# A change to a kernel

A Trainium2 kernel in Tile. Each change is traced through the code before it is run; then its result is given, and at the end why.

## The inputs

From the reference program:

~~~python
D_MODEL = 1024
BATCH = 1
SEQ = 512
DEPTH = 2
GRID_W = 64
HEAD_DIM = 64
Q_BLOCK = 128
ROPE_THETA = 10000.0
EPS = 1e-6
A_HEADS = 8
A_KV_HEADS = 2
B_HEADS = 8
B_Q_RANK = 384
B_KV_RANK = 256
B_NOPE = 64
B_ROPE = 32
B_V = 64
C_HEADS = 16
C_WIN_ROWS = 8
C_WIN_COLS = 16
D_FF = 4 * D_MODEL
A_Q = A_HEADS * HEAD_DIM
A_KV = A_KV_HEADS * HEAD_DIM
EVEN_SPLITS = (A_Q, A_Q + A_KV, A_Q + 2 * A_KV, A_Q + 2 * A_KV + B_Q_RANK,
               A_Q + 2 * A_KV + B_Q_RANK + B_KV_RANK)
EVEN_IN = A_Q + 2 * A_KV + B_Q_RANK + B_KV_RANK + B_ROPE
MIX_WIDTH = A_HEADS * HEAD_DIM + B_HEADS * B_V
C_WIDTH = C_HEADS * HEAD_DIM
N_EVEN = (DEPTH + 1) // 2
N_ODD = DEPTH // 2
kernel_name = "hybrid_gqa_mla_natten_encoder"
_drawn_inputs = setup_inputs
def setup_inputs(seed: int = 0) -> dict:
    key = jax.random.key(seed)
    ks = jax.random.split(key, 20)
    def w(k, shape, fan_in):
        return jax.random.normal(k, shape, jnp.float32) * (fan_in ** -0.5)
    def gain(k, shape):
        return 1.0 + 0.05 * jax.random.normal(k, shape, jnp.float32)
    return {
        "x": jax.random.normal(ks[0], (BATCH, SEQ, D_MODEL), jnp.float32),
        "norm_mix": gain(ks[1], (DEPTH, D_MODEL)),
        "ev_w_in": w(ks[2], (N_EVEN, D_MODEL, EVEN_IN), D_MODEL),
        "ev_a_q_norm": gain(ks[3], (N_EVEN, HEAD_DIM)),
        "ev_a_k_norm": gain(ks[4], (N_EVEN, HEAD_DIM)),
        "ev_b_q_norm": gain(ks[5], (N_EVEN, B_Q_RANK)),
        "ev_b_w_uq": w(ks[6], (N_EVEN, B_Q_RANK, B_HEADS * (B_NOPE + B_ROPE)), B_Q_RANK),
        "ev_b_kv_norm": gain(ks[7], (N_EVEN, B_KV_RANK)),
        "ev_b_w_ukv": w(ks[8], (N_EVEN, B_KV_RANK, B_HEADS * (B_NOPE + B_V)), B_KV_RANK),
        "ev_w_out": w(ks[9], (N_EVEN, MIX_WIDTH, D_MODEL), MIX_WIDTH),
        "od_w_qkv": w(ks[10], (N_ODD, D_MODEL, 3 * C_WIDTH), D_MODEL),
        "od_rpb": 0.1 * jax.random.normal(ks[11], (N_ODD, C_HEADS, 2 * C_WIN_ROWS - 1, 2 * C_WIN_COLS - 1), jnp.float32),
        "od_w_out": w(ks[12], (N_ODD, C_WIDTH, D_MODEL), C_WIDTH),
        "norm_ffn": gain(ks[13], (DEPTH, D_MODEL)),
        "ffn_w_up": w(ks[14], (DEPTH, D_MODEL, D_FF), D_MODEL),
        "ffn_w_down": w(ks[15], (DEPTH, D_FF, D_MODEL), D_FF),
        "final_norm": gain(ks[16], (D_MODEL,)),
    }
def setup_inputs(seed=0):
    import zlib
    import numpy as np
    out = dict(_drawn_inputs(seed))
    spreads = {}
    factors = {'norm_mix': 3.628,
     'ev_a_q_norm': 8.0,
     'ev_a_k_norm': 8.0,
     'ev_b_q_norm': 8.0,
     'ev_b_kv_norm': 8.0,
     'od_rpb': 7.032}
    for name, (base, spread) in spreads.items():
        noise = np.random.default_rng([zlib.crc32(name.encode()), seed]).standard_normal(out[name].shape)
        drawn = base * np.exp(spread * noise) if base else spread * noise
        out[name] = __import__('jax').numpy.asarray(drawn.astype(out[name].dtype))
    for name, factor in factors.items():
        out[name] = (out[name] * factor).astype(out[name].dtype)
    return out
~~~

## The kernel

This version passes the check below. Parts that the changes do not touch are left out, as marked.

~~~python
import math
from contextlib import ExitStack
import concourse.bass as bass
import concourse.tile as tile
from concourse import mybir
from concourse._compat import with_exitstack
F32 = mybir.dt.float32
F32R = mybir.dt.float32r
I32 = mybir.dt.int32
AF = mybir.ActivationFunctionType
ALU = mybir.AluOpType
AX = mybir.AxisListType
PSUM = bass.MemoryType.PSUM
S = 512
D = 1024
P = 128
KD = D // P
FF = 4 * D
EPS = 1e-6
NEG = -1e30
NSLOT = 30
ROWS = 8
COLS = 64
C_ID, C_I1, C_I2, C_ROPE = 0, 128, 178, 182
N_CST = C_ROPE + 4 * S
def f32(ap):
    return ap.bitcast(F32)
@with_exitstack
def encoder_kernel(ctx: ExitStack, tc: tile.TileContext, ins, out, dbg=None):
    nc = tc.nc
    PE, ACT, DVE, POOL, SP = nc.tensor, nc.scalar, nc.vector, nc.gpsimd, nc.sync
    big = ctx.enter_context(tc.tile_pool(name="big", bufs=1))
    wp = ctx.enter_context(tc.tile_pool(name="wp", bufs=3))
    scp = ctx.enter_context(tc.tile_pool(name="scp", bufs=6))
    pp = ctx.enter_context(tc.tile_pool(name="pp", bufs=4))
    tp = ctx.enter_context(tc.tile_pool(name="tp", bufs=6))
    ps = ctx.enter_context(tc.tile_pool(name="ps", bufs=1, space=PSUM))
    dr = ctx.enter_context(tc.tile_pool(name="dr", bufs=1, space=bass.MemoryType.DRAM))
    free = list(range(NSLOT))
    def take(n=1):
        assert len(free) >= n, "out of slots"
        got = [free.pop(0) for _ in range(n)]
        return got
    def give(*slots):
        free.extend(slots)
    cnt = [0]
    def nm(s):
        cnt[0] += 1
        return f"{s}_{cnt[0]}"
    class Slot:
        def __init__(self, dt=F32R):
            self.i = take()[0]
            self.t = big.tile([P, 1024], dt, tag=f"a{self.i}", name=nm("a"))
        def pair(self):
            return self.t.rearrange("p (a b) -> p a b", a=2)
        def free(self):
            give(self.i)
    def bank(tag, bufs):
        return ps.tile([P, 512], F32, tag=tag, bufs=bufs, name=nm(tag))
    def mmb():
        return bank("mm", 4)
    def sbk():
        return bank("s", 1)
    def stb():
        return bank("t", 2)
    def ob():
        return bank("o", 1)
    def scratch(dt=F32):
        return scp.tile([P, 512], dt, tag="sc", name=nm("sc"))
    def tiny(n, dt=F32):
        return tp.tile([P, n], dt, tag=f"ti{n}", name=nm("ti"))
    def keep(shape, dt, name):
        return big.tile(shape, dt, tag=name, name=name)
    cst = keep([P, C_ROPE], F32, "cst")
    ident = cst[:, C_ID : C_ID + P]
    hT = keep([P, KD, S], F32, "hT")
# ... lines 77 to 92 left out
    for half in range(2):
# ... lines 94 to 98 left out
    def gmix(l, k):
        return gT[:, 8 * l + k : 8 * l + k + 1]
    def gffn(l, k):
        return gT[:, 16 + 8 * l + k : 17 + 8 * l + k]
    def gfin(k):
        return gT[:, 32 + k : 33 + k]
# ... lines 105 to 107 left out
        DVE.tensor_scalar(yi, v.bitcast(I32), 1, None, op0=ALU.logical_shift_right)
# ... lines 109 to 111 left out
        for _ in range(3):
# ... lines 113 to 119 left out
    def chunk(parts, nk, ncol, heads=None):
        raw = wp.tile([P, 1024], F32, tag="raw", name=nm("raw"))
        r3 = raw[:, 0 : nk * ncol].rearrange("p (k n) -> p k n", k=nk)
        for lo, n, src in parts:
            SP.dma_start(r3[:, :, lo : lo + n], src)
        hi = wp.tile([P, 1024], F32R, tag="whi", name=nm("whi"))
        lo_ = wp.tile([P, 1024], F32R, tag="wlo", name=nm("wlo"))
        m = nk * ncol
        v = lambda t: t[:, 0:m].rearrange("p (k n) -> p k n", k=nk)
        if heads is None:
            ACT.activation(hi[:, 0:m], raw[:, 0:m], AF.Copy)
            DVE.tensor_tensor(lo_[:, 0:m], raw[:, 0:m], f32(hi[:, 0:m]), op=ALU.subtract)
        else:
            na, nb = heads
            hn = ncol // (na + nb)
            r4 = r3.rearrange("p k (h e) -> p k h e", h=hn)
            for e0, n, o in ((0, na, 0), (na, nb, hn * na)):
                z = [v(t)[:, :, o : o + hn * n].rearrange("p k (h e) -> p k h e", h=hn) for t in (hi, lo_)]
                src = r4[:, :, :, e0 : e0 + n]
                ACT.activation(z[0], src, AF.Copy)
                DVE.tensor_tensor(z[1], src, f32(z[0]), op=ALU.subtract)
        return v(hi), v(lo_)
    def rows(w, k0, nk):
        return w[k0 * P : (k0 + nk) * P, :].rearrange("(k p) n -> p k n", p=P)
    flip = [0]
    def group(alt):
        flip[0] ^= 1
        if alt and flip[0]:
            return [sbk(), stb(), stb(), ob()]
        return [mmb() for _ in range(4)]
    def dense(w, xk, col0, ncols, evac, kstep=2, k0=0, alt=False):
        mt = [(o, min(P, ncols - o)) for o in range(0, ncols, P)]
        banks = group(alt) if len(mt) == 4 else [mmb() for _ in mt]
        nk = len(xk)
        for kk in range(0, nk, kstep):
            n = min(kstep, nk - kk)
            hi, lo = chunk([(0, ncols, rows(w, k0 + kk, n)[:, :, col0 : col0 + ncols])], n, ncols)
            for k in range(n):
                x = xk[kk + k]
                for b, (o, m) in zip(banks, mt):
                    mm3(b[0:m, :], hi[:, k, o : o + m], lo[:, k, o : o + m], x[:, 0, :], x[:, 1, :],
                        kk + k == 0, kk + k == nk - 1)
        for j, (b, (o, m)) in enumerate(zip(banks, mt)):
            evac(j, b[0:m, :])
    def mm3(o, wh, wl, xh, xl, first, last):
        PE.matmul(o, wh, xh, start=first, stop=False)
        PE.matmul(o, wh, xl, start=False, stop=False)
        PE.matmul(o, wl, xh, start=False, stop=last)
    def split_g(src, g, dst):
        ACT.activation(dst[:, 0, :], src, AF.Copy, scale=g)
        DVE.scalar_tensor_tensor(dst[:, 1, :], src, g, f32(dst[:, 0, :]), op0=ALU.mult, op1=ALU.subtract)
    def natural(ap):
        return ap.rearrange("p (c r) -> p r c", r=ROWS)
    def sumsq_acc(k, acc, nat=False):
        sq = acc if k == 0 else scratch()
        if nat:
            ACT.activation(sq.rearrange("p (r c) -> p r c", r=ROWS), natural(hT[:, k, :]), AF.Square)
        else:
            ACT.activation(sq, hT[:, k, :], AF.Square)
        if k:
            POOL.tensor_tensor(acc, acc, sq, op=ALU.add)
    def compact_r(acc):
        b = stb()
        for i in range(4):
            PE.matmul(b[:, i : i + 1], acc[:, i * P : (i + 1) * P], ones[:, 0:1], start=True, stop=True)
        v = tiny(4)
        DVE.tensor_scalar(v, b[:, 0:4], 1.0 / D, EPS, op0=ALU.mult, op1=ALU.add)
        return rsqrt(v, 4)
    def bcast_cols(col_ap, nparts, bk):
        for i in range(4):
            PE.transpose(bk[0:nparts, i * P : (i + 1) * P], col_ap(i), ident)
    X = [Slot() for _ in range(KD)]
# ... lines 192 to 204 left out
    for s_ in xq:
# ... lines 206 to 210 left out
    rpA, rpB = Slot(F32), Slot(F32)
    for j, s_ in enumerate((rpA, rpB)):
        SP.dma_start(s_.t, ins["cst"][:, C_ROPE + 2 * S * j : C_ROPE + 2 * S * (j + 1)])
    (cosA, sinA), (cosB, sinB) = ((s_.t[:, 0:S], s_.t[:, S:]) for s_ in (rpA, rpB))
    XP = [s_.pair() for s_ in X]
    w_in = ins["ev_w_in"][0]
    sw16 = [q ^ 16 for q in range(32)]
    sw8 = [q ^ 8 for q in range(32)]
    def rope(src, cos, sin, mask, n=P):
        sh = scratch()
        DVE.stream_shuffle(sh[0:n, :], src[0:n, :], mask)
        c = scratch()
        POOL.tensor_tensor(c[0:n, :], src[0:n, :], cos[0:n, :], op=ALU.mult)
        DVE.tensor_tensor(sh[0:n, :], sh[0:n, :], sin[0:n, :], op=ALU.mult)
        DVE.tensor_tensor(c[0:n, :], c[0:n, :], sh[0:n, :], op=ALU.add)
        return c
    def stats_to_tok(bk, n, name):
        st = scratch()
        ACT.activation(st[0:n, :], bk[0:n, :], AF.Copy)
        tb = stb()
        for i in range(4):
            PE.transpose(tb[:, i * n : (i + 1) * n], st[0:n, i * P : (i + 1) * P], ident[0:n, 0:n])
        v = keep([P, 4 * n], F32, name)
        v3 = v.rearrange("p (i n) -> p i n", i=4)
        DVE.tensor_tensor(v3, tb[:, 0 : 4 * n].rearrange("p (i n) -> p i n", i=4),
                          r0sq.unsqueeze(2).to_broadcast([P, 4, n]), op=ALU.mult)
        DVE.tensor_scalar(v, v, 1.0, EPS, op0=ALU.mult, op1=ALU.add)
        y = rsqrt(v, 4 * n)
        DVE.tensor_tensor(v3, y.rearrange("p (i n) -> p i n", i=4),
                          r0.unsqueeze(2).to_broadcast([P, 4, n]), op=ALU.mult)
        return v3
    QA = [Slot() for _ in range(4)]
    st1 = ob()
    def stat(src, idx, total, lhs, bk, n):
        sq = scratch()
        ACT.activation(sq, src, AF.Square)
        PE.matmul(bk[0:n, :], lhs, sq, start=idx == 0, stop=idx == total - 1)
    def ind1(t):
        return cst[:, C_I1 + 10 * t : C_I1 + 10 * t + 10]
    def ind2(t):
        return cst[:, C_I2 + 2 * t : C_I2 + 2 * t + 2]
    def ev_q(t, b):
        stat(b, t, 5, ind1(t), st1, 10)
        qg = scratch()
        ACT.activation(qg, b, AF.Copy, scale=gT[:, 45:46])
        rt = rope(qg, cosA, sinA, sw16)
        q = QA[t].pair()
        for e in range(2):
            a, z = 64 * e, 64 * (1 - e)
            ACT.activation(q[a : a + 64, e, :], rt[a : a + 64, :], AF.Copy)
            DVE.tensor_tensor(q[z : z + 64, e, :], rt[a : a + 64, :], f32(q[a : a + 64, e, :]), op=ALU.subtract)
    dense(w_in, XP, 0, 512, ev_q)
    r0 = keep([P, 4], F32, "r0")
    r0sq = keep([P, 4], F32, "r0sq")
    DVE.tensor_copy(r0, compact_r(acc))
    DVE.tensor_tensor(r0sq, r0, r0, op=ALU.mult)
    KA = [Slot() for _ in range(2)]
    VA = Slot()
    VAv = VA.t.rearrange("p (i v e) -> p i v e", i=4, v=2)
    cqS = [Slot() for _ in range(3)]
    ckS = [Slot() for _ in range(2)]
    hold = {}
    def ev_ka(b):
        stat(b, 4, 5, ind1(4), st1, 10)
        kg = scratch()
        ACT.activation(kg, b, AF.Copy, scale=gT[:, 46:47])
# ... lines 277 to 281 left out
        bk = stb()
# ... lines 283 to 287 left out
        DVE.tensor_tensor(kn, krot, bk, op=ALU.mult)
# ... lines 289 to 294 left out
    def ev_va(b):
        vs = scratch()
        ACT.activation(vs, b, AF.Copy)
        tb = stb()
        for i in range(4):
            PE.transpose(tb[:, i * P : (i + 1) * P], vs[:, i * P : (i + 1) * P], ident)
        for i in range(4):
            src = tb[:, i * P : (i + 1) * P].rearrange("p (v e) -> p v e", v=2)
            ACT.activation(VAv[:, i, :, 0:64], src, AF.Copy, scale=r0[:, i : i + 1])
            DVE.scalar_tensor_tensor(VAv[:, i, :, 64:128], src, r0[:, i : i + 1], f32(VAv[:, i, :, 0:64]),
                                     op0=ALU.mult, op1=ALU.subtract)
    def ev_cq(t, b):
        stat2(t, b)
        split_g(b, gT[:, 40 + t : 41 + t], cqS[t].pair())
    def ev_ckv(t, b):
        stat2(3 + t, b)
        split_g(b, gT[:, 43 + t : 44 + t], ckS[t].pair())
    sqs = {}
    def stat2(t, b):
# ... lines 314 to 320 left out
        if t in (2, 4):
            if t == 2:
                sqs["bk"] = stb()
            PE.matmul(sqs["bk"][0:2, :], ind2(0 if t == 2 else 1), sq.t[:, 0:512], start=t == 2, stop=t == 4)
            sq.free()
    def ev_g1(j, b):
        if j == 0:
            ev_ka(b)
        elif j == 1:
            ev_va(b)
        else:
            ev_cq(j - 2, b)
    dense(w_in, XP, 512, 512, ev_g1)
    rpA.free()
    PTS = {}
    def attn_head(passes, scale, V, vlhs, pair_tile, odd):
        o = ob()
        for half in range(2):
            pth, ptl = Slot(), Slot()
            h3 = pth.t.rearrange("p (k q) -> p k q", k=4)
            l3 = ptl.t.rearrange("p (k q) -> p k q", k=4)
            for u in range(2):
                i = 2 * half + u
                s = sbk()
                pl = passes(i)
                for n, (lh, rh) in enumerate(pl):
                    PE.matmul(s, lh, rh, start=n == 0, stop=n == len(pl) - 1)
                t = tiny(4)
                p = pp.tile([P, 512], F32, tag="p", name=nm("p"))
                DVE.tensor_tensor_reduce(p, s, zeros.to_broadcast([P, S]), op0=ALU.add, op1=ALU.min, scale=scale(i),
                                         scalar=3e38, accum_out=t[:, 1:2])
                ACT.activation(p, p, AF.Exp, bias=t[:, 1:2], scale=-1.0, accum_out=t[:, 2:3])
                DVE.reciprocal(t[:, 3:4], t[:, 2:3])
                POOL.tensor_scalar(p, p, t[:, 3:4], 1.0, op0=ALU.mult, op1=ALU.mult)
                tb = stb()
                for k in range(4):
                    PE.transpose(tb[:, k * P : (k + 1) * P], p[:, k * P : (k + 1) * P], ident)
                t3 = tb.rearrange("p (k q) -> p k q", k=4)
                ACT.activation(h3[:, :, u * P : (u + 1) * P], t3, AF.Copy)
                DVE.tensor_tensor(l3[:, :, u * P : (u + 1) * P], t3, f32(h3[:, :, u * P : (u + 1) * P]),
                                  op=ALU.subtract)
            for k in range(4):
                for n, m3 in enumerate((h3, l3)):
                    PE.matmul(o[:, 256 * half : 256 * half + 256], vlhs(k), m3[:, k, :],
                              start=k == 0 and n == 0, stop=k == 3 and n == 1, skip_group_check=True)
            pth.free()
            ptl.free()
        fold_o(o, pair_tile, odd)
    def fold_o(o, pair_tile, odd):
        c = scratch()
        ACT.activation(c[0:64, :], o[64:128, :], AF.Copy)
        a = 64 * odd
        DVE.tensor_tensor(pair_tile[a : a + 64, :], o[0:64, :], c[0:64, :], op=ALU.add)
    def split(src, dst):
        ACT.activation(dst[:, 0, :], src, AF.Copy)
        DVE.tensor_tensor(dst[:, 1, :], src, f32(dst[:, 0, :]), op=ALU.subtract)
    O = []
    scA = hold["scA"]
    for t in range(4):
        pt = scratch()
        for e in range(2):
            h = 2 * t + e
            kv = h // 4
            q, k = QA[t].pair(), KA[kv].pair()
            attn_head(
                lambda i, q=q, k=k, e=e: [(q[:, e, i * P : (i + 1) * P], k[:, 0, :]),
                                          (q[:, e, i * P : (i + 1) * P], k[:, 1, :])],
                lambda i, h=h: scA[:, i, h : h + 1],
                VA, lambda kt, kv=kv: VAv[:, kt, kv, :], pt, e)
        QA[t].free()
        if t == 1:
            KA[0].free()
        if t == 3:
            KA[1].free()
            VA.free()
        os_ = Slot()
        split(pt, os_.pair())
        O.append(os_)
    kst = Slot()
    def ev_g2(j, b):
        if j == 0:
            ev_cq(2, b)
        elif j < 3:
            ev_ckv(j - 1, b)
        else:
            kc = scratch()
            ACT.activation(kc[0:32, :], b[0:32, :], AF.Copy)
            kr = rope(kc, cosB, sinB, sw8, 32)
            bk = stb()
            bcast_cols(lambda i: r0[:, i : i + 1].to_broadcast([P, 32]), 32, bk)
            DVE.tensor_tensor(kr[0:32, :], kr[0:32, :], bk[0:32, :], op=ALU.mult)
            kp = kst.pair()
            ACT.activation(kp[0:32, 0, :], kr[0:32, :], AF.Copy)
            DVE.tensor_tensor(kp[0:32, 1, :], kr[0:32, :], f32(kp[0:32, 0, :]), op=ALU.subtract)
    dense(w_in, XP, 1024, 416, ev_g2)
    for s_ in X:
        s_.free()
    sB = stats_to_tok(sqs["bk"], 2, "rsB")
    scB = keep([P, 4], F32, "scB")
    DVE.tensor_scalar(scB, sB[:, :, 0], -(96.0 ** -0.5), 1.0, op0=ALU.mult, op1=ALU.mult)
    bk = stb()
    bcast_cols(lambda i: sB[:, i, 1:2].to_broadcast([P, P]), P, bk)
    skvb = Slot(F32)
    ACT.activation(skvb.t[:, 0:512], bk, AF.Copy)
    w_uq, w_ukv = ins["ev_b_w_uq"][0], ins["ev_b_w_ukv"][0]
    CQ, CK = [s_.pair() for s_ in cqS], [s_.pair() for s_ in ckS]
    def projB(g):
        Q = [Slot() for _ in range(4)]
        K = [Slot() for _ in range(4)]
        V = [Slot() for _ in range(2)]
        ch = [chunk([(0, 384, rows(w_uq, 0, 2)[:, :, 384 * g : 384 * g + 384])], 2, 384, (64, 32)),
              chunk([(0, 384, rows(w_uq, 2, 1)[:, :, 384 * g : 384 * g + 384])], 1, 384, (64, 32))]
        banks = [mmb() for _ in range(3)]
        for k in range(3):
            hi, lo = (z[:, k % 2, :] for z in ch[k // 2])
            for m, b in enumerate(banks):
                sl = slice(m * P, (m + 1) * P)
                mm3(b, hi[:, sl], lo[:, sl], CQ[k][:, 0, :], CQ[k][:, 1, :], k == 0, k == 2)
        b = banks[2]
        qc = scratch()
        ACT.activation(qc, b, AF.Copy)
        qr = rope(qc, cosB, sinB, sw8)
        stg = Slot()
        split(qr, stg.pair())
        for j in range(4):
            SP.dma_start(f32(Q[j].pair()[64:96, :, :]), f32(stg.pair()[32 * j : 32 * j + 32, :, :]))
            SP.dma_start(f32(K[j].pair()[64:96, :, :]), f32(kst.pair()[0:32, :, :]))
        stg.free()
        for j in range(4):
            b, a = banks[j // 2], 64 * (j % 2)
            q = Q[j].pair()
            ACT.activation(q[0:64, 0, :], b[a : a + 64, :], AF.Copy)
            DVE.tensor_tensor(q[0:64, 1, :], b[a : a + 64, :], f32(q[0:64, 0, :]), op=ALU.subtract)
        hi, lo = chunk([(0, 512, rows(w_ukv, 0, 2)[:, :, 512 * g : 512 * g + 512])], 2, 512, (64, 64))
        banks = [mmb() for _ in range(2)]
        for k in range(2):
            for m, b in enumerate(banks):
                sl = slice(m * P, (m + 1) * P)
                mm3(b, hi[:, k, sl], lo[:, k, sl], CK[k][:, 0, :], CK[k][:, 1, :], k == 0, k == 1)
        for m in range(2):
            kn = scratch()
            DVE.tensor_tensor(kn, banks[m], skvb.t[:, 0:512], op=ALU.mult)
            for e in range(2):
                kp = K[2 * m + e].pair()
                ACT.activation(kp[0:64, 0, :], kn[64 * e : 64 * e + 64, :], AF.Copy)
                if e == 0:
                    DVE.tensor_tensor(kp[0:64, 1, :], kn[0:64, :], f32(kp[0:64, 0, :]), op=ALU.subtract)
                else:
                    hi_t = scratch(F32R)
                    ACT.activation(hi_t[64:128, :], kn[64:128, :], AF.Copy)
                    DVE.tensor_tensor(kp[0:64, 1, :], kn[64:128, :], f32(hi_t[64:128, :]), op=ALU.subtract)
        for ip in range(2):
            b = mmb()
            v = V[ip].t.rearrange("p (i h e) -> p i h e", i=2, h=4)
            for ii in range(2):
                i = 2 * ip + ii
                for k in range(2):
                    ts = slice(i * P, (i + 1) * P)
                    o = b[:, 256 * ii : 256 * ii + 256]
                    wh, wl = hi[:, k, 256:512], lo[:, k, 256:512]
                    PE.matmul(o, CK[k][:, 0, ts], wh, start=k == 0, stop=False, skip_group_check=True)
                    PE.matmul(o, CK[k][:, 0, ts], wl, start=False, stop=False, skip_group_check=True)
                    PE.matmul(o, CK[k][:, 1, ts], wh, start=False, stop=k == 1, skip_group_check=True)
                src = b[:, 256 * ii : 256 * ii + 256].rearrange("p (h e) -> p h e", h=4)
                ACT.activation(v[:, ii, :, 0:64], src, AF.Copy, scale=sB[:, i, 1:2])
                DVE.scalar_tensor_tensor(v[:, ii, :, 64:128], src, sB[:, i, 1:2], f32(v[:, ii, :, 0:64]),
                                         op0=ALU.mult, op1=ALU.subtract)
        return Q, K, V
    def attnB(g, QKV):
        Q, K, V = QKV
        vv = [s_.t.rearrange("p (i h e) -> p i h e", i=2, h=4) for s_ in V]
        for t in range(2):
            pt = scratch()
            for e in range(2):
                j = 2 * t + e
                q, k = Q[j].pair(), K[j].pair()
                def passes(i, q=q, k=k):
                    ts = slice(i * P, (i + 1) * P)
                    return [(q[0:96, 0, ts], k[0:96, 0, :]), (q[0:96, 1, ts], k[0:96, 0, :]),
                            (q[0:96, 0, ts], k[0:96, 1, :])]
                attn_head(passes, lambda i: scB[:, i : i + 1], V,
                          lambda kt, j=j: vv[kt // 2][:, kt % 2, j, :], pt, e)
                Q[j].free()
                K[j].free()
            os_ = Slot()
            split(pt, os_.pair())
            O.append(os_)
        for s_ in V:
            s_.free()
    def out_proj(w, k0, n):
        ok = [O[k].pair() for k in range(k0, k0 + n)]
        for c in range(2):
            def ev(j, b, c=c):
                m = 4 * c + j
                DVE.tensor_tensor(hT[:, m, :], hT[:, m, :], b, op=ALU.add)
            dense(w, ok, 512 * c, 512, ev, k0=k0)
    qkv = projB(0)
    attnB(0, qkv)
    qkv = projB(1)
    for s_ in cqS + ckS + [kst, skvb, rpB]:
        s_.free()
    attnB(1, qkv)
    w_out = ins["ev_w_out"][0]
    out_proj(w_out, 0, 6)
    out_proj(w_out, 6, 2)
    for s_ in O:
        s_.free()
    O.clear()
    def mlp(l, after=None):
        X = [Slot() for _ in range(KD)]
        acc = keep([P, S], F32, "acc")
        for k in range(KD):
            split_g(hT[:, k, :], gffn(l, k), X[k].pair())
            sumsq_acc(k, acc)
        xp = [s_.pair() for s_ in X]
        r2b = keep([P, S], F32, "rb")
        for stage in range(2):
            U = [Slot() for _ in range(16)]
            for c in range(4):
                def ev(j, b, c=c):
                    u = U[4 * c + j].pair()
                    t = scratch()
                    ACT.activation(t, b, AF.Relu)
                    uu = scratch()
                    POOL.tensor_tensor(uu, t, t, op=ALU.mult)
                    ACT.activation(u[:, 0, :], uu, AF.Copy)
                    DVE.tensor_tensor(u[:, 1, :], uu, f32(u[:, 0, :]), op=ALU.subtract)
                dense(ins["ffn_w_up"][l], xp, 2048 * stage + 512 * c, 512, ev, alt=True)
            if stage == 0:
                b = stb()
                PE.matmul(b, ones, acc, start=True, stop=True)
                v = scratch()
                DVE.tensor_scalar(v, b, 1.0 / D, EPS, op0=ALU.mult, op1=ALU.add)
                DVE.reciprocal(r2b, v)
            else:
                for s_ in X:
                    s_.free()
            up = [s_.pair() for s_ in U]
            for c in range(2):
                def ev(j, b, c=c):
                    m = 4 * c + j
                    t = scratch()
                    DVE.tensor_tensor(t, b, r2b, op=ALU.mult)
                    DVE.tensor_tensor(hT[:, m, :], hT[:, m, :], t, op=ALU.add)
                    if stage == 1 and after:
                        after(m)
                dense(ins["ffn_w_down"][l], up, 512 * c, 512, ev, k0=16 * stage, alt=True)
            for s_ in U:
                s_.free()
    mlp(0)
    bx = dr.tile([16, 2, P, 256], F32, name="bx")
    R = Slot(F32)
    Fi = Slot(F32)
    Fe = Slot(F32)
    rpb = ins["od_rpb"][0]
    for qr in range(8):
        SP.dma_start(R.t[16 * qr : 16 * qr + 16, 0:248],
# ... lines 578 to 592 left out
    X = [Slot() for _ in range(KD)]
# ... lines 594 to 597 left out
    XP = [s_.pair() for s_ in X]
    w_qkv = ins["od_w_qkv"][0]
    def rows_r1():
        r1 = keep([P, 4], F32, "r1")
        DVE.tensor_copy(r1, compact_r(acc))
        bk = stb()
        bcast_cols(lambda i: r1[:, i : i + 1].to_broadcast([P, P]), P, bk)
        rb = keep([P, S], F32, "rb")
        ACT.activation(rb, bk, AF.Copy)
        hold["r1"], hold["rb"] = r1, rb
    def projC(g):
        Q = [Slot() for _ in range(2)]
        QE = [scp.tile([P, 2, P], F32R, tag="qe", bufs=4, name=nm("qe")) for _ in range(2)]
        K = [Slot() for _ in range(4)]
        V = [Slot() for _ in range(2)]
        banks = [mmb() for _ in range(4)]
        for kk in range(0, KD, 2):
            src = rows(w_qkv, kk, 2)
            hi, lo = chunk([(0, 256, src[:, :, 256 * g : 256 * g + 256]),
                            (256, 256, src[:, :, D + 256 * g : D + 256 * g + 256])], 2, 512)
            for k in range(2):
                x = XP[kk + k]
                for m, b in enumerate(banks):
                    mm3(b, hi[:, k, m * P : (m + 1) * P], lo[:, k, m * P : (m + 1) * P], x[:, 0, :], x[:, 1, :],
                        kk + k == 0, kk + k == KD - 1)
        if g == 0:
            rows_r1()
        r1, rb = hold["r1"], hold["rb"]
        for t in range(2):
            qn = scratch()
            DVE.scalar_tensor_tensor(qn, banks[t], 0.125, rb, op0=ALU.mult, op1=ALU.mult)
            kn = scratch()
            DVE.tensor_tensor(kn, banks[2 + t], rb, op=ALU.mult)
            q = Q[t].pair()
            for e in range(2):
                a, z = 64 * e, 64 * (1 - e)
                ACT.activation(q[a : a + 64, e, :], qn[a : a + 64, :], AF.Copy)
                DVE.tensor_tensor(q[z : z + 64, e, :], qn[a : a + 64, :], f32(q[a : a + 64, e, :]), op=ALU.subtract)
                kt = K[2 * t + e].pair()
                ACT.activation(kt[a : a + 64, 0, :], kn[a : a + 64, :], AF.Copy)
                DVE.tensor_tensor(kt[a : a + 64, 1, :], kn[a : a + 64, :], f32(kt[a : a + 64, 0, :]), op=ALU.subtract)
                SP.dma_start(f32(kt[z : z + 64, :, :]), f32(kt[a : a + 64, :, :]))
                for z in range(2):
                    SP.dma_start(f32(QE[t][:, e, 64 * z : 64 * z + 64]), f32(q[:, e, 448 - 448 * z : 512 - 448 * z]))
        banks = [mmb() for _ in range(2)]
        for kk in range(0, KD, 4):
            hi, lo = chunk([(0, 256, rows(w_qkv, kk, 4)[:, :, 2 * D + 256 * g : 2 * D + 256 * g + 256])], 4, 256)
            for k in range(4):
                x = XP[kk + k]
                first, last = kk + k == 0, kk + k == KD - 1
                for i in range(4):
                    o = banks[i // 2][:, 256 * (i % 2) : 256 * (i % 2) + 256]
                    ts = slice(i * P, (i + 1) * P)
                    PE.matmul(o, x[:, 0, ts], hi[:, k, :], start=first and i % 2 == 0, stop=False, skip_group_check=True)
                    PE.matmul(o, x[:, 0, ts], lo[:, k, :], start=False, stop=False, skip_group_check=True)
                    PE.matmul(o, x[:, 1, ts], hi[:, k, :], start=False, stop=last, skip_group_check=True)
        for i in range(4):
            v = V[i // 2].t.rearrange("p (i h e) -> p i h e", i=2, h=4)[:, i % 2]
            src = banks[i // 2][:, 256 * (i % 2) : 256 * (i % 2) + 256].rearrange("p (h e) -> p h e", h=4)
            ACT.activation(v[:, :, 0:64], src, AF.Copy, scale=r1[:, i : i + 1])
            DVE.scalar_tensor_tensor(v[:, :, 64:128], src, r1[:, i : i + 1], f32(v[:, :, 0:64]),
                                     op0=ALU.mult, op1=ALU.subtract)
        return Q, QE, K, V
    def attnC(g, QKV):
        Q, QE, K, V = QKV
        vv = [s_.t.rearrange("p (i h e) -> p i h e", i=2, h=4) for s_ in V]
        for t in range(2):
            pt = scratch()
            for e in range(2):
                j = 2 * t + e
                hd = 4 * g + j
                bias = scp.tile([P, 2, 256], F32, tag="bias", bufs=2, name=nm("bias"))
                SP.dma_start(bias, bx[hd].rearrange("t q k -> q t k"))
                q, k = Q[t].pair(), K[j].pair()
                pth, ptl = Slot(), Slot()
                sb, pe, T1, T2 = None, None, None, None
                for n_, u in enumerate((3, 0, 1, 2)):
                    if n_ % 2 == 0:
# ... lines 676 to 683 left out
                    for n in range(2):
                        PE.matmul(s, lh, rh[n], start=n == 0, stop=n == 1, skip_group_check=True)
                    tt = tiny(4)
                    pt2 = pp.tile([P, 512], F32, tag="p", name=nm("p"))
                    sp, p = pt2[:, 0:256], pt2[:, 256:512]
                    DVE.tensor_tensor_reduce(sp, s, bias[:, 0 if u < 3 else 1, :], op0=ALU.add, op1=ALU.min,
                                             scale=-1.0, scalar=3e38, accum_out=tt[:, 0:1])
                    ACT.activation(p, sp, AF.Exp, bias=tt[:, 0:1], scale=-1.0, accum_out=tt[:, 1:2])
                    DVE.reciprocal(tt[:, 2:3], tt[:, 1:2])
                    POOL.tensor_scalar(p, p, tt[:, 2:3], 1.0, op0=ALU.mult, op1=ALU.mult)
                    if u == 3:
                        pe = p
                        T1 = stb()
                        PE.transpose(T1[:, 0:128], p[:, 0:128], ident)
                    elif u == 0:
                        PE.transpose(T1[:, 128:256], p[:, 0:128], ident)
                        PE.transpose(T1[:, 256:384], p[:, 128:256], ident)
                    elif u == 1:
                        PE.transpose(T1[:, 384:512], p[:, 0:128], ident)
                        ACT.activation(pth.t[:, 448:896], T1[:, 64:512], AF.Copy)
                        DVE.tensor_tensor(ptl.t[:, 448:896], T1[:, 64:512], f32(pth.t[:, 448:896]), op=ALU.subtract)
                        T2 = stb()
# ... lines 706 to 721 left out
                ptl.free()
                fold_o(o, pt, e)
                K[j].free()
            Q[t].free()
            os_ = Slot()
            split(pt, os_.pair())
            O.append(os_)
        for s_ in V:
            s_.free()
    for g in range(4):
        qkv = projC(g)
        if g == 3:
            for s_ in X:
                s_.free()
        attnC(g, qkv)
    out_proj(ins["od_w_out"][0], 0, 6)
    out_proj(ins["od_w_out"][0], 6, 2)
    for s_ in O:
        s_.free()
    O.clear()
    def after(m):
        if m == 0:
            hold["acc"] = keep([P, S], F32, "acc")
        sumsq_acc(m, hold["acc"], True)
    mlp(1, after)
    Y = [Slot(F32) for _ in range(4)]
    G = [Slot(F32) for _ in range(4)]
# ... lines 749 to 770 left out
        half = d // 2
# ... lines 772 to 792 left out
_INS = ["x", "norm_mix", "ev_w_in", "ev_a_q_norm", "ev_a_k_norm", "ev_b_q_norm", "ev_b_w_uq", "ev_b_kv_norm",
        "ev_b_w_ukv", "ev_w_out", "od_w_qkv", "od_rpb", "od_w_out", "norm_ffn", "ffn_w_up", "ffn_w_down",
        "final_norm"]
def kernel(**inputs):
# ... lines 797 to 801 left out
    for name in _INS + ["cst"]:
        a = np.ascontiguousarray(inputs[name] if name != "cst" else constants())
        arrays[f"in_{name}_dram"] = a
        aps[name] = nc.dram_tensor(f"in_{name}_dram", a.shape, mybir.dt.from_np(a.dtype), kind="ExternalInput").ap()
    out = nc.dram_tensor("out_0_dram", (1, S, D), F32, kind="ExternalOutput").ap()
# ... lines 807 to 811 left out
~~~

## The check

Each version is built for the chip and then run in the instruction-level simulator with its race detector on. The run must end, and the outputs must be finite and agree with the reference within bounds. A version can fail by a data race, a semaphore race, a deadlock, NaN or inf, wrong values, a read of memory that it has not written, or a refusal by the build. The simulator fills memory that was never written with NaN and refuses most reads of bytes that still belong to an earlier tile. Tile gives a tile its slot at its first write; tiles of one tag take their slots in the order in which the code first writes them, while other ready work may be reordered; a deadlock over slots is found when the kernel is built. The race detector takes semaphore waits and drains, with what follows from them, as order. Queue order serves between TensorE's matmuls and transposes, except in the row-tile case below; on another engine it does not order a compute instruction's write after an earlier compute instruction's read, whatever the distance. It also counts as data races, when nothing orders them, two engines on one PSUM bank and 32-partition quadrant, reads included; two matmuls from different row tiles of one tiling mode into one bank and quadrant; and two Pool instructions in which different Q7 cores both read or both write the same 16 partitions, the cores being counted from each operand's start partition. A wait on an engine's compute instruction covers its earlier compute instructions. Most reads of SBUF or PSUM bytes last written under another tensor's name are refused, padding included.

## Change 1, to the kernel above

~~~diff
--- before.py
+++ after.py
@@ -31,7 +31,7 @@
     PE, ACT, DVE, POOL, SP = nc.tensor, nc.scalar, nc.vector, nc.gpsimd, nc.sync
     big = ctx.enter_context(tc.tile_pool(name="big", bufs=1))
     wp = ctx.enter_context(tc.tile_pool(name="wp", bufs=3))
-    scp = ctx.enter_context(tc.tile_pool(name="scp", bufs=6))
+    scp = ctx.enter_context(tc.tile_pool(name="scp", bufs=5))
     pp = ctx.enter_context(tc.tile_pool(name="pp", bufs=4))
     tp = ctx.enter_context(tc.tile_pool(name="tp", bufs=6))
     ps = ctx.enter_context(tc.tile_pool(name="ps", bufs=1, space=PSUM))
@@ -141,6 +141,23 @@
         return v(hi), v(lo_)
     def rows(w, k0, nk):
         return w[k0 * P : (k0 + nk) * P, :].rearrange("(k p) n -> p k n", p=P)
+    def run(gen):
+        for _ in gen:
+            pass
+    def chain(*gens):
+        for g in gens:
+            yield from g
+    def weave(main, steps, fill, start=0.0, done=1.0):
+        n, got, fl = 0, 0, list_len(fill)
+        for _ in main:
+            n += 1
+            want = fl[1] * min(1.0, max(0.0, (n / steps - start) / (done - start)))
+            while got < want and next(fl[0], None) is not None:
+                got += 1
+        for _ in fl[0]:
+            pass
+    def list_len(fill):
+        return (iter(fill[0]), fill[1])
     flip = [0]
     def group(alt):
         flip[0] ^= 1
@@ -159,8 +176,11 @@
                 for b, (o, m) in zip(banks, mt):
                     mm3(b[0:m, :], hi[:, k, o : o + m], lo[:, k, o : o + m], x[:, 0, :], x[:, 1, :],
                         kk + k == 0, kk + k == nk - 1)
+            if kk + n < nk:
+                yield 1
         for j, (b, (o, m)) in enumerate(zip(banks, mt)):
             evac(j, b[0:m, :])
+        yield 1
     def mm3(o, wh, wl, xh, xl, first, last):
         PE.matmul(o, wh, xh, start=first, stop=False)
         PE.matmul(o, wh, xl, start=False, stop=False)
@@ -259,7 +279,7 @@
             a, z = 64 * e, 64 * (1 - e)
             ACT.activation(q[a : a + 64, e, :], rt[a : a + 64, :], AF.Copy)
             DVE.tensor_tensor(q[z : z + 64, e, :], rt[a : a + 64, :], f32(q[a : a + 64, e, :]), op=ALU.subtract)
-    dense(w_in, XP, 0, 512, ev_q)
+    run(dense(w_in, XP, 0, 512, ev_q))
     r0 = keep([P, 4], F32, "r0")
     r0sq = keep([P, 4], F32, "r0sq")
     DVE.tensor_copy(r0, compact_r(acc))
@@ -330,10 +350,10 @@
             ev_va(b)
         else:
             ev_cq(j - 2, b)
-    dense(w_in, XP, 512, 512, ev_g1)
+    run(dense(w_in, XP, 512, 512, ev_g1))
     rpA.free()
     PTS = {}
-    def attn_head(passes, scale, V, vlhs, pair_tile, odd):
+    def attn_head(passes, scale, vlhs, pair_tile, odd):
         o = ob()
         for half in range(2):
             pth, ptl = Slot(), Slot()
@@ -359,13 +379,18 @@
                 ACT.activation(h3[:, :, u * P : (u + 1) * P], t3, AF.Copy)
                 DVE.tensor_tensor(l3[:, :, u * P : (u + 1) * P], t3, f32(h3[:, :, u * P : (u + 1) * P]),
                                   op=ALU.subtract)
+                if u == 0:
+                    yield 1
             for k in range(4):
                 for n, m3 in enumerate((h3, l3)):
                     PE.matmul(o[:, 256 * half : 256 * half + 256], vlhs(k), m3[:, k, :],
                               start=k == 0 and n == 0, stop=k == 3 and n == 1, skip_group_check=True)
             pth.free()
             ptl.free()
+            if half == 0:
+                yield 1
         fold_o(o, pair_tile, odd)
+        yield 1
     def fold_o(o, pair_tile, odd):
         c = scratch()
         ACT.activation(c[0:64, :], o[64:128, :], AF.Copy)
@@ -376,26 +401,25 @@
         DVE.tensor_tensor(dst[:, 1, :], src, f32(dst[:, 0, :]), op=ALU.subtract)
     O = []
     scA = hold["scA"]
-    for t in range(4):
-        pt = scratch()
-        for e in range(2):
-            h = 2 * t + e
-            kv = h // 4
-            q, k = QA[t].pair(), KA[kv].pair()
-            attn_head(
-                lambda i, q=q, k=k, e=e: [(q[:, e, i * P : (i + 1) * P], k[:, 0, :]),
-                                          (q[:, e, i * P : (i + 1) * P], k[:, 1, :])],
-                lambda i, h=h: scA[:, i, h : h + 1],
-                VA, lambda kt, kv=kv: VAv[:, kt, kv, :], pt, e)
-        QA[t].free()
-        if t == 1:
-            KA[0].free()
-        if t == 3:
-            KA[1].free()
-            VA.free()
-        os_ = Slot()
-        split(pt, os_.pair())
-        O.append(os_)
+    def attnA():
+        for t in range(4):
+            pt = scp.tile([P, S], F32, tag="pt", bufs=1, name=nm("pt"))
+            for e in range(2):
+                h = 2 * t + e
+                kv = h // 4
+                q, k = QA[t].pair(), KA[kv].pair()
+                yield from attn_head(
+                    lambda i, q=q, k=k, e=e: [(q[:, e, i * P : (i + 1) * P], k[:, z, :]) for z in range(2)],
+                    lambda i, h=h: scA[:, i, h : h + 1], lambda kt, kv=kv: VAv[:, kt, kv, :], pt, e)
+            QA[t].free()
+            if t == 1:
+                KA[0].free()
+            if t == 3:
+                KA[1].free()
+                VA.free()
+            os_ = Slot()
+            split(pt, os_.pair())
+            O.append(os_)
     kst = Slot()
     def ev_g2(j, b):
         if j == 0:
@@ -412,22 +436,24 @@
             kp = kst.pair()
             ACT.activation(kp[0:32, 0, :], kr[0:32, :], AF.Copy)
             DVE.tensor_tensor(kp[0:32, 1, :], kr[0:32, :], f32(kp[0:32, 0, :]), op=ALU.subtract)
-    dense(w_in, XP, 1024, 416, ev_g2)
-    for s_ in X:
-        s_.free()
-    sB = stats_to_tok(sqs["bk"], 2, "rsB")
-    scB = keep([P, 4], F32, "scB")
-    DVE.tensor_scalar(scB, sB[:, :, 0], -(96.0 ** -0.5), 1.0, op0=ALU.mult, op1=ALU.mult)
-    bk = stb()
-    bcast_cols(lambda i: sB[:, i, 1:2].to_broadcast([P, P]), P, bk)
-    skvb = Slot(F32)
-    ACT.activation(skvb.t[:, 0:512], bk, AF.Copy)
+    def prepB():
+        yield from dense(w_in, XP, 1024, 416, ev_g2)
+        for s_ in X:
+            s_.free()
+        sB = stats_to_tok(sqs["bk"], 2, "rsB")
+        scB = keep([P, 4], F32, "scB")
+        DVE.tensor_scalar(scB, sB[:, :, 0], -(96.0 ** -0.5), 1.0, op0=ALU.mult, op1=ALU.mult)
+        bk = stb()
+        bcast_cols(lambda i: sB[:, i, 1:2].to_broadcast([P, P]), P, bk)
+        skvb = Slot(F32)
+        ACT.activation(skvb.t[:, 0:512], bk, AF.Copy)
+        hold["sB"], hold["scB"], hold["skvb"] = sB, scB, skvb
+        yield 1
     w_uq, w_ukv = ins["ev_b_w_uq"][0], ins["ev_b_w_ukv"][0]
     CQ, CK = [s_.pair() for s_ in cqS], [s_.pair() for s_ in ckS]
-    def projB(g):
+    def projB(g, res):
+        sB, skvb = hold["sB"], hold["skvb"]
         Q = [Slot() for _ in range(4)]
-        K = [Slot() for _ in range(4)]
-        V = [Slot() for _ in range(2)]
         ch = [chunk([(0, 384, rows(w_uq, 0, 2)[:, :, 384 * g : 384 * g + 384])], 2, 384, (64, 32)),
               chunk([(0, 384, rows(w_uq, 2, 1)[:, :, 384 * g : 384 * g + 384])], 1, 384, (64, 32))]
         banks = [mmb() for _ in range(3)]
@@ -436,6 +462,7 @@
             for m, b in enumerate(banks):
                 sl = slice(m * P, (m + 1) * P)
                 mm3(b, hi[:, sl], lo[:, sl], CQ[k][:, 0, :], CQ[k][:, 1, :], k == 0, k == 2)
+        yield 1
         b = banks[2]
         qc = scratch()
         ACT.activation(qc, b, AF.Copy)
@@ -444,19 +471,26 @@
         split(qr, stg.pair())
         for j in range(4):
             SP.dma_start(f32(Q[j].pair()[64:96, :, :]), f32(stg.pair()[32 * j : 32 * j + 32, :, :]))
+        stg.free()
+        if g == 1:
+            for s_ in cqS + [rpB]:
+                s_.free()
+        K = [Slot() for _ in range(4)]
+        for j in range(4):
             SP.dma_start(f32(K[j].pair()[64:96, :, :]), f32(kst.pair()[0:32, :, :]))
-        stg.free()
         for j in range(4):
             b, a = banks[j // 2], 64 * (j % 2)
             q = Q[j].pair()
             ACT.activation(q[0:64, 0, :], b[a : a + 64, :], AF.Copy)
             DVE.tensor_tensor(q[0:64, 1, :], b[a : a + 64, :], f32(q[0:64, 0, :]), op=ALU.subtract)
+        yield 1
         hi, lo = chunk([(0, 512, rows(w_ukv, 0, 2)[:, :, 512 * g : 512 * g + 512])], 2, 512, (64, 64))
         banks = [mmb() for _ in range(2)]
         for k in range(2):
             for m, b in enumerate(banks):
                 sl = slice(m * P, (m + 1) * P)
                 mm3(b, hi[:, k, sl], lo[:, k, sl], CK[k][:, 0, :], CK[k][:, 1, :], k == 0, k == 1)
+        yield 1
         for m in range(2):
             kn = scratch()
             DVE.tensor_tensor(kn, banks[m], skvb.t[:, 0:512], op=ALU.mult)
@@ -469,6 +503,8 @@
                     hi_t = scratch(F32R)
                     ACT.activation(hi_t[64:128, :], kn[64:128, :], AF.Copy)
                     DVE.tensor_tensor(kp[0:64, 1, :], kn[64:128, :], f32(hi_t[64:128, :]), op=ALU.subtract)
+        yield 1
+        V = [Slot() for _ in range(2)]
         for ip in range(2):
             b = mmb()
             v = V[ip].t.rearrange("p (i h e) -> p i h e", i=2, h=4)
@@ -485,12 +521,16 @@
                 ACT.activation(v[:, ii, :, 0:64], src, AF.Copy, scale=sB[:, i, 1:2])
                 DVE.scalar_tensor_tensor(v[:, ii, :, 64:128], src, sB[:, i, 1:2], f32(v[:, ii, :, 0:64]),
                                          op0=ALU.mult, op1=ALU.subtract)
-        return Q, K, V
-    def attnB(g, QKV):
+        if g == 1:
+            for s_ in ckS + [kst, skvb]:
+                s_.free()
+        res.extend((Q, K, V))
+        yield 1
+    def attnB(QKV):
         Q, K, V = QKV
         vv = [s_.t.rearrange("p (i h e) -> p i h e", i=2, h=4) for s_ in V]
         for t in range(2):
-            pt = scratch()
+            pt = scp.tile([P, S], F32, tag="pt", bufs=1, name=nm("pt"))
             for e in range(2):
                 j = 2 * t + e
                 q, k = Q[j].pair(), K[j].pair()
@@ -498,7 +538,7 @@
                     ts = slice(i * P, (i + 1) * P)
                     return [(q[0:96, 0, ts], k[0:96, 0, :]), (q[0:96, 1, ts], k[0:96, 0, :]),
                             (q[0:96, 0, ts], k[0:96, 1, :])]
-                attn_head(passes, lambda i: scB[:, i : i + 1], V,
+                yield from attn_head(passes, lambda i: hold["scB"][:, i : i + 1],
                           lambda kt, j=j: vv[kt // 2][:, kt % 2, j, :], pt, e)
                 Q[j].free()
                 K[j].free()
@@ -507,22 +547,18 @@
             O.append(os_)
         for s_ in V:
             s_.free()
-    def out_proj(w, k0, n):
-        ok = [O[k].pair() for k in range(k0, k0 + n)]
-        for c in range(2):
-            def ev(j, b, c=c):
-                m = 4 * c + j
-                DVE.tensor_tensor(hT[:, m, :], hT[:, m, :], b, op=ALU.add)
-            dense(w, ok, 512 * c, 512, ev, k0=k0)
-    qkv = projB(0)
-    attnB(0, qkv)
-    qkv = projB(1)
-    for s_ in cqS + ckS + [kst, skvb, rpB]:
-        s_.free()
-    attnB(1, qkv)
+    def out_proj(w, c, k0, n):
+        def ev(j, b):
+            m = 4 * c + j
+            DVE.tensor_tensor(hT[:, m, :], hT[:, m, :], b, op=ALU.add)
+        yield from dense(w, [O[k].pair() for k in range(k0, k0 + n)], 512 * c, 512, ev, k0=k0)
     w_out = ins["ev_w_out"][0]
-    out_proj(w_out, 0, 6)
-    out_proj(w_out, 6, 2)
+    B0, B1 = [], []
+    weave(attnA(), 32, (chain(prepB(), projB(0, B0)), 10))
+    weave(attnB(B0), 16, (chain(out_proj(w_out, 0, 0, 4), projB(1, B1)), 7))
+    weave(attnB(B1), 16, (out_proj(w_out, 1, 0, 6), 3))
+    run(out_proj(w_out, 0, 4, 4))
+    run(out_proj(w_out, 1, 6, 2))
     for s_ in O:
         s_.free()
     O.clear()
@@ -545,7 +581,7 @@
                     POOL.tensor_tensor(uu, t, t, op=ALU.mult)
                     ACT.activation(u[:, 0, :], uu, AF.Copy)
                     DVE.tensor_tensor(u[:, 1, :], uu, f32(u[:, 0, :]), op=ALU.subtract)
-                dense(ins["ffn_w_up"][l], xp, 2048 * stage + 512 * c, 512, ev, alt=True)
+                run(dense(ins["ffn_w_up"][l], xp, 2048 * stage + 512 * c, 512, ev, alt=True))
             if stage == 0:
                 b = stb()
                 PE.matmul(b, ones, acc, start=True, stop=True)
@@ -564,7 +600,7 @@
                     DVE.tensor_tensor(hT[:, m, :], hT[:, m, :], t, op=ALU.add)
                     if stage == 1 and after:
                         after(m)
-                dense(ins["ffn_w_down"][l], up, 512 * c, 512, ev, k0=16 * stage, alt=True)
+                run(dense(ins["ffn_w_down"][l], up, 512 * c, 512, ev, k0=16 * stage, alt=True))
             for s_ in U:
                 s_.free()
     mlp(0)
@@ -605,7 +641,7 @@
         rb = keep([P, S], F32, "rb")
         ACT.activation(rb, bk, AF.Copy)
         hold["r1"], hold["rb"] = r1, rb
-    def projC(g):
+    def projC(g, res):
         Q = [Slot() for _ in range(2)]
         QE = [scp.tile([P, 2, P], F32R, tag="qe", bufs=4, name=nm("qe")) for _ in range(2)]
         K = [Slot() for _ in range(4)]
@@ -620,6 +656,7 @@
                 for m, b in enumerate(banks):
                     mm3(b, hi[:, k, m * P : (m + 1) * P], lo[:, k, m * P : (m + 1) * P], x[:, 0, :], x[:, 1, :],
                         kk + k == 0, kk + k == KD - 1)
+            yield 1
         if g == 0:
             rows_r1()
         r1, rb = hold["r1"], hold["rb"]
@@ -639,6 +676,7 @@
                 SP.dma_start(f32(kt[z : z + 64, :, :]), f32(kt[a : a + 64, :, :]))
                 for z in range(2):
                     SP.dma_start(f32(QE[t][:, e, 64 * z : 64 * z + 64]), f32(q[:, e, 448 - 448 * z : 512 - 448 * z]))
+        yield 1
         banks = [mmb() for _ in range(2)]
         for kk in range(0, KD, 4):
             hi, lo = chunk([(0, 256, rows(w_qkv, kk, 4)[:, :, 2 * D + 256 * g : 2 * D + 256 * g + 256])], 4, 256)
@@ -651,18 +689,21 @@
                     PE.matmul(o, x[:, 0, ts], hi[:, k, :], start=first and i % 2 == 0, stop=False, skip_group_check=True)
                     PE.matmul(o, x[:, 0, ts], lo[:, k, :], start=False, stop=False, skip_group_check=True)
                     PE.matmul(o, x[:, 1, ts], hi[:, k, :], start=False, stop=last, skip_group_check=True)
+            if kk == 0:
+                yield 1
         for i in range(4):
             v = V[i // 2].t.rearrange("p (i h e) -> p i h e", i=2, h=4)[:, i % 2]
             src = banks[i // 2][:, 256 * (i % 2) : 256 * (i % 2) + 256].rearrange("p (h e) -> p h e", h=4)
             ACT.activation(v[:, :, 0:64], src, AF.Copy, scale=r1[:, i : i + 1])
             DVE.scalar_tensor_tensor(v[:, :, 64:128], src, r1[:, i : i + 1], f32(v[:, :, 0:64]),
                                      op0=ALU.mult, op1=ALU.subtract)
-        return Q, QE, K, V
+        res.extend((Q, QE, K, V))
+        yield 1
     def attnC(g, QKV):
         Q, QE, K, V = QKV
         vv = [s_.t.rearrange("p (i h e) -> p i h e", i=2, h=4) for s_ in V]
         for t in range(2):
-            pt = scratch()
+            pt = scp.tile([P, S], F32, tag="pt", bufs=1, name=nm("pt"))
             for e in range(2):
                 j = 2 * t + e
                 hd = 4 * g + j
@@ -691,6 +732,7 @@
                     ACT.activation(p, sp, AF.Exp, bias=tt[:, 0:1], scale=-1.0, accum_out=tt[:, 1:2])
                     DVE.reciprocal(tt[:, 2:3], tt[:, 1:2])
                     POOL.tensor_scalar(p, p, tt[:, 2:3], 1.0, op0=ALU.mult, op1=ALU.mult)
+                    yield 1
                     if u == 3:
                         pe = p
                         T1 = stb()
@@ -728,14 +770,17 @@
             O.append(os_)
         for s_ in V:
             s_.free()
-    for g in range(4):
-        qkv = projC(g)
-        if g == 3:
-            for s_ in X:
-                s_.free()
-        attnC(g, qkv)
-    out_proj(ins["od_w_out"][0], 0, 6)
-    out_proj(ins["od_w_out"][0], 6, 2)
+    w_out1 = ins["od_w_out"][0]
+    sets = [[] for _ in range(4)]
+    run(projC(0, sets[0]))
+    for g in range(3):
+        weave(attnC(g, sets[g]), 16, (projC(g + 1, sets[g + 1]), 7))
+    for s_ in X:
+        s_.free()
+    weave(attnC(3, sets[3]), 16, (out_proj(w_out1, 0, 0, 6), 3))
+    run(out_proj(w_out1, 1, 0, 6))
+    run(out_proj(w_out1, 0, 6, 2))
+    run(out_proj(w_out1, 1, 6, 2))
     for s_ in O:
         s_.free()
     O.clear()
~~~

### Trace

1. Hunks in order.
- `scp` bufs 6 to 5: tag "sc" has 5 slots.
- `run`, `chain`, `weave`, `list_len`: Python drivers that interleave tracing.
- `dense` becomes a generator: it yields after each chunk but the last and once after the evacuation.
- Plain `dense` calls are wrapped in `run`.
- `attn_head` yields 4 times a head; tags "o", "s", "t", "p" and two Slots.
- `attnA`, `attnB`, `attnC`: `pt` moves to the new tag "pt", bufs=1.
- `prepB` holds the 416-column dense, the X frees and `stats_to_tok(sqs["bk"])`.
- `projB`: K and V Slots are taken later, frees move inside, 5 yields.
- `out_proj(w, c, k0, n)` handles one column half.
- Three weaves in layer 0, four in layer 1; `projC` yields 7 times, `attnC` once per u.

2. Timing of the first weave. `steps=32`, fill count 10, so `want = 10*n/32`, and fill step g fires at the first n with want > g-1. That gives n = 1, 4, 7, 10, 13, 17, 20, 23, 26, 29.
- `prepB`: nk=8, kstep=2, so steps 1 to 3 are chunks kk=0,2,4.
- Step 4 (n=10) is the last chunk plus the evacuation through `ev_g2`.
- Step 5 (n=13) is the X frees and `stats_to_tok`.
- Steps 6 to 10 are `projB(0)`.

Head h covers n = 4h+1 to 4h+4. n=10 is head 2 after the half-0 yield. Main steps 11, 12 and 13 are therefore traced between fill steps 4 and 5.

3. How long does `sqs["bk"]` live? `ev_g2` j=0 calls `ev_cq(2, b)`, which calls `stat2(2, b)`: `sqs["bk"] = stb()`, then a matmul with `start=t == 2`. j=1 gives `stat2(3)`, and j=2 gives `stat2(4)` with `stop=t == 4`. Lines 314 to 320 are left out; the printed lines suffice. j=3 takes a second tile, `bk = stb()`, which `bcast_cols` writes and `DVE.tensor_tensor(kr, kr, bk)` reads at once. Tag "t" has `bank("t", 2)`, two slots. The only reader of `sqs["bk"]` is `ACT.activation(st[0:n, :], bk[0:n, :], AF.Copy)` in `stats_to_tok`, now at n=13. In the passing code that read followed the dense directly.

4. Tag "t" tiles in write order:
- T0 = `sqs["bk"]` (n=10)
- T1 = `bk` of j=3 (n=10)
- T2 = `tb` of head 2, half 1, u=0 (step 11)
- T3 = `tb` of u=1 (step 12)
- T4 = `tb` of head 3, half 0, u=0 (step 13)
- T5 = `tb` in `stats_to_tok`

Does holding T0 close a cycle? If slots rotated strictly, T2 would need T0's slot. Tile instead gives a slot from the free pool at first write. T0 keeps one slot, and T1 is released after the DVE multiply, which depends on nothing later. T2, T3 and T4 can pass in turn through the second slot, since each is released after its ACT copy and DVE subtract.

5. The release of T0 needs `st = scratch()` to be first written, after the earlier "sc" tiles. The last of those is `c` in `fold_o` of head 2 (step 12). It needs `o`, which needs T2 and T3, and those complete through the second slot. Then `st` is written, T0 is released, and T5 follows T4. The "t" tag runs on one slot for a while, and no cycle forms.

6. Tag "sc" with 5 slots. `pt` has left the tag.
- `ev_q`: sq, qg, sh, c give at most 4 tiles, each consumed within the call.
- `ev_g2` j=3: kc, sh, c give 3.
- `projB`: qc, sh, c, then kn and hi_t.
- No scratch tile is held across a yield; `qc` through `split(qr, ...)` lies inside one step.
- `ev_ka` is partly left out, with `kg`, `krot` and `kn` visible: among what is visible sq, kg, sh, c, kn make 5, and sq is released early.

No shortage appears. One 2 KiB slot is lost and one gained, so SBUF stays level.

7. Slot count in the first weave (`NSLOT = 30`, `assert len(free) >= n`). Held at the start: X 8, rpB 1, QA 4, KA 2, VA 1, cqS 3, ckS 2, kst 1 = 22. `stat2` also uses Slot `sq` tiles, of which at most one persists by the printed `sq.free()`. pth and ptl bring the count to 24 or 25.
- n=8: QA0 is freed and O0 taken when the generator resumes, net 0.
- n=13: X freed and skvb taken, base 15.
- Step 17: KA0 freed, base 14; Q adds 4, giving 18.
- n=20: stg is temporary, K adds 4, giving 22.
- n=29: V adds 2, giving 24, plus pth and ptl 26.
- End: KA1 and VA are freed, giving 22.

The list is never exhausted.

8. Slot count in the second weave. Held: rpB, cqS 3, ckS 2, kst, skvb = 8, O 4, B0 10, total 22. Steps 16, fill 7: want = 7n/16 fires at n = 1, 3, 5, 7, 10, 12, 14. `chain(...)` is lazy, and O[0..3] exist. `out_proj(0,0,4)` takes steps 1 and 2.
- n=5: Q0 and K0 were freed on resume (20), pth and ptl make 22, Q1 adds 4, giving 26.
- n=7: head 1, half 1, u=0 holds 2 Slots, so 26. stg makes 27 and is freed, 4 more are freed (22), and K adds 4, giving 26.
- n=14: lower again.

The count fits. The freed cqS were last read by the matmuls at n=5, and rpB by `rope` just before. At n=14 ckS, kst and skvb are freed after their last reads.

9. Coverage of `out_proj`. Layer 0: c=0 gets k 0..3 and 4..7; c=1 gets 0..5 and 6..7. In the third weave O has 6 entries when the fill starts. `rows(w, k0 + kk, n)` matches `O[k0..]`. Layer 1: both halves get 0..5 and 6..7. Each row block is added exactly once.

10. Tag "mm" across yields. Attention A and B use only "s", "t" and "o", and the woven `dense` has alt=False, so "mm" belongs to the fill alone. In `attnC`, lines 676 to 683 and 706 to 721 are left out, so the bank of `s` and `o` is unseen. If `sb` came from `mmb()`, it would meet the 4 open banks of `projC`. That cannot be settled from the printed lines.

11. Layer 1 Slots. X 8, set g 8, pth and ptl 2, set g+1 8 taken at the first fill step (n=1): 26, plus O (2g) and R, Fi, Fe if still held.
- g=0: 26, or 29 with the three held.
- g=1: O=2 gives 28.
- g=2: O=4 gives 8+4+8+2+8 = 30 at n=1, exactly the limit.

The assert passes at 30 only if R, Fi and Fe are freed in lines 578 to 592, which are left out. After n=1, each K[j] is freed before the next take, and `os_` follows `Q[t].free()`.

12. Tag "qe", bufs=4: sets g and g+1 hold 2 each, so 4 are live. Set g+2 is written only in the next weave, after `attnC(g)` has been traced in full. That fits exactly. `rb` and `r1` are written in the `run` of `projC(0)` before any weave. With "pt" at bufs=1, each tile is read by `split` before the next `fold_o`.

13. Weighing. No printed line gives a certain fault. The riskiest new access is the delayed read of `sqs["bk"]` while T2 to T4 need tag "t". It is closed by `bank("t", 2)`, because T1 is released at `DVE.tensor_tensor(kr[0:32, :], kr[0:32, :], bk[0:32, :], ...)`. Remaining risks, in the order they would be met: the count of exactly 30 Slots at g=2, then a slot cycle found at the build if scheduling pins that order. The forecast is a pass, with moderate confidence.

Verdict before the run: it passes the check (chance of passing: 57 in 100).

### Result

The version passed the check.

## Why change 1 passed

A near version deadlocked:

~~~text
DeadlockException: Deadlock detected!
Tile a_417_1840 (needed by I-1841, InstActivation from kernel.py::400) is waiting for a slot of tag 'a2' of pool 'big' (bufs=1); all of that tag's slots are held by a_234_1122.
Tile a_408_1813 (needed by I-1830, InstActivation from kernel.py::379) is waiting for a slot of tag 'a26' of pool 'big' (bufs=1); all of that tag's slots are held by a_87_433.
Tile t_429_1900 (needed by I-1901, InstMatmult from kernel.py::377) is waiting for a slot of tag 't' of pool 'ps' (bufs=2); all of that tag's slots are held by t_413_1825, t_421_1869.
[cut]
~~~

From that version to this one:

~~~diff
--- before.py
+++ after.py
@@ -455,6 +455,4 @@
         sB, skvb = hold["sB"], hold["skvb"]
         Q = [Slot() for _ in range(4)]
-        K = [Slot() for _ in range(4)]
-        V = [Slot() for _ in range(2)]
         ch = [chunk([(0, 384, rows(w_uq, 0, 2)[:, :, 384 * g : 384 * g + 384])], 2, 384, (64, 32)),
               chunk([(0, 384, rows(w_uq, 2, 1)[:, :, 384 * g : 384 * g + 384])], 1, 384, (64, 32))]
@@ -474,6 +472,11 @@
         for j in range(4):
             SP.dma_start(f32(Q[j].pair()[64:96, :, :]), f32(stg.pair()[32 * j : 32 * j + 32, :, :]))
+        stg.free()
+        if g == 1:
+            for s_ in cqS + [rpB]:
+                s_.free()
+        K = [Slot() for _ in range(4)]
+        for j in range(4):
             SP.dma_start(f32(K[j].pair()[64:96, :, :]), f32(kst.pair()[0:32, :, :]))
-        stg.free()
         for j in range(4):
             b, a = banks[j // 2], 64 * (j % 2)
@@ -502,4 +505,5 @@
                     DVE.tensor_tensor(kp[0:64, 1, :], kn[64:128, :], f32(hi_t[64:128, :]), op=ALU.subtract)
         yield 1
+        V = [Slot() for _ in range(2)]
         for ip in range(2):
             b = mmb()
@@ -518,4 +522,7 @@
                 DVE.scalar_tensor_tensor(v[:, ii, :, 64:128], src, sB[:, i, 1:2], f32(v[:, ii, :, 0:64]),
                                          op0=ALU.mult, op1=ALU.subtract)
+        if g == 1:
+            for s_ in ckS + [kst, skvb]:
+                s_.free()
         res.extend((Q, K, V))
         yield 1
@@ -548,10 +555,6 @@
     w_out = ins["ev_w_out"][0]
     B0, B1 = [], []
-    def freeB():
-        for s_ in cqS + ckS + [kst, hold["skvb"], rpB]:
-            s_.free()
-        return iter(())
     weave(attnA(), 32, (chain(prepB(), projB(0, B0)), 10))
-    weave(attnB(B0), 16, (chain(projB(1, B1), freeB(), out_proj(w_out, 0, 0, 4)), 7))
+    weave(attnB(B0), 16, (chain(out_proj(w_out, 0, 0, 4), projB(1, B1)), 7))
     weave(attnB(B1), 16, (out_proj(w_out, 1, 0, 6), 3))
     run(out_proj(w_out, 0, 4, 4))
~~~

The weak place is the Slot list. `free()` only returns an index, and the next `Slot()` makes a tile under the same bufs=1 tag. By the code and the message, that tile's first write waits until every reader of the holder is done, so a free must be traced after the last read wherever that read waits, directly or not, for the new tile.

This version does that inside `projB`. `for s_ in cqS + [rpB]` follows the CQ matmuls and `rope`, and `for s_ in ckS + [kst, skvb]` follows the last CK matmul. The passing kernel freed them after `qkv = projB(1)`.

In the near version `freeB` has no `yield`, so it ran while the arguments of `chain(...)` were built, before `projB(1, B1)` read anything. By hand count (not run), 8 indices were free ahead of these 8. pth, ptl, Q, K and V took 12, leaving ckS[1], kst, skvb, rpB. The next pth then got ckS[1]'s tag (a_408 waiting for 'a26'), and `stg` in `split` got skvb's (a_417 waiting for 'a2'). Counting the `nm` calls back from a_408 gives 417 for `stg` and 234 for skvb, the holder that the message names. The wait on tag 't' likely follows, since `tb` cannot be copied into that pth. V[1] likely took ckS[0]'s tag, which its own matmuls still read; the message is cut and does not name it. Tile found the deadlock while building, so no program resulted.

On a chip. No chip run of this version is shown, and a pass in the simulator leaves that open.

The trace in hindsight. Step 8 decided it, by placing both groups of frees after their last reads and counting a peak of 27 Slots. Step 13 ranked the delayed read of `sqs["bk"]` as riskiest, while the near run points at the frees. The pass settles three doubts for the check: tag "t" on one slot forms no cycle (steps 4, 5), the banks of `attnC` do not clash with `projC` (step 10), and the 30 Slots at g=2 fit (step 11). Steps 3, 6, 7, 10 and 11 rested partly on left-out lines of `stat2`, `ev_ka`, `attnC` and the R, Fi, Fe handling.

To carry over. When tracing is interleaved through generators and freed indices are reused as bufs=1 tags, check when each free really executes in Python, since a helper without `yield` runs as soon as it is called. Each free must come after the last traced read of its tile, wherever that read waits, directly or not, for a new tile that takes the same index.
